# A change to a kernel

A Trainium2 kernel in Tile. Each change is traced through the code before it is run; then its result is given, and at the end why.

## The inputs

From the reference program:

~~~python
D_MODEL = 1024
BATCH = 1
SEQ = 2048
DEPTH = 1
MIX_WIDTH = D_MODEL
SB_WIDTH = D_MODEL // 2
SB_HEADS = 8
SB_HEAD_DIM = SB_WIDTH // SB_HEADS
POOL_WIDTH = MIX_WIDTH - SB_WIDTH
POOL_WINDOWS = (2, 4, 8, 16)
POOL_GROUPS = len(POOL_WINDOWS)
POOL_GROUP_DIM = POOL_WIDTH // POOL_GROUPS
IN_WIDTH = 3 * SB_WIDTH + POOL_WIDTH
D_FF = -(-8 * D_MODEL // (3 * 256)) * 256
Q_BLOCK = 128
N_MOD = 6
EPS = 1e-6
kernel_name = "hybrid_stickbreak_pool_block"
_drawn_inputs = setup_inputs
def setup_inputs(seed: int = 0) -> dict:
    key = jax.random.key(seed)
    ks = jax.random.split(key, 16)
    f32 = jnp.float32
    def nrm(k, shape, fan_in):
        return jax.random.normal(k, shape, f32) * fan_in ** -0.5
    def gain(k):
        return 1.0 + 0.05 * jax.random.normal(k, (DEPTH, D_MODEL), f32)
    return {
        "x": jax.random.normal(ks[0], (BATCH, SEQ, D_MODEL), f32),
        "c": jax.random.normal(ks[1], (BATCH, D_MODEL), f32),
        "w_cond": nrm(ks[2], (DEPTH, D_MODEL, N_MOD * D_MODEL), D_MODEL),
        "b_cond": 0.01 * jax.random.normal(ks[3], (DEPTH, N_MOD * D_MODEL), f32),
        "g_mix_pre": gain(ks[4]),
        "g_mix_post": gain(ks[5]),
        "w_in": nrm(ks[6], (DEPTH, D_MODEL, IN_WIDTH), D_MODEL),
        "w_pool": nrm(ks[7], (DEPTH, POOL_GROUPS, POOL_GROUP_DIM, POOL_GROUP_DIM), POOL_GROUP_DIM),
        "pool_scale": 1.0 + 0.1 * jax.random.normal(ks[8], (DEPTH, POOL_WIDTH), f32),
        "w_out": nrm(ks[9], (DEPTH, MIX_WIDTH, D_MODEL), MIX_WIDTH),
        "g_ffn_pre": gain(ks[10]),
        "g_ffn_post": gain(ks[11]),
        "w_gate": nrm(ks[12], (DEPTH, D_MODEL, D_FF), D_MODEL),
        "w_up": nrm(ks[13], (DEPTH, D_MODEL, D_FF), D_MODEL),
        "w_down": nrm(ks[14], (DEPTH, D_FF, D_MODEL), D_FF),
    }
def setup_inputs(seed=0):
    import zlib
    import numpy as np
    out = dict(_drawn_inputs(seed))
    spreads = {}
    factors = {'b_cond': 3.724}
    for name, (base, spread) in spreads.items():
        noise = np.random.default_rng([zlib.crc32(name.encode()), seed]).standard_normal(out[name].shape)
        drawn = base * np.exp(spread * noise) if base else spread * noise
        out[name] = __import__('jax').numpy.asarray(drawn.astype(out[name].dtype))
    for name, factor in factors.items():
        out[name] = (out[name] * factor).astype(out[name].dtype)
    return out
~~~

## The kernel

This version passes the check below. Parts that the changes do not touch are left out, as marked.

~~~python
import itertools
from contextlib import ExitStack
import concourse.bass as bass
import concourse.tile as tile
from concourse import mybir
from concourse.masks import make_identity
from concourse._compat import with_exitstack
F32 = mybir.dt.float32
F32R = mybir.dt.float32r
AF = mybir.ActivationFunctionType
ALU = mybir.AluOpType
ET = mybir.EngineType
PSUM = bass.MemoryType.PSUM
DRAM = bass.MemoryType.DRAM
P = 128
S = 2048
D = 1024
KC = D // P
HK = KC // 2
# ... lines 20 to 24 left out
NF = DFF // P
TB = 512
# ... lines 27 to 32 left out
FT = {"tr": 4, "gs": 3, "u4": 1, "gf": 1, "sr": 4, "s": 6, "u2": 2, "w320": 1, "u3": 2, "w321": 1, "p1": 1, "cu": 2}
PAIRS, HELD = 6, 4
HELD_AT = (20, 12)
RB = PAIRS - 1
# ... lines 37 to 39 left out
def block_kernel(ctx, tc, x, c, w_cond, b_cond, g_mix_pre, g_mix_post, w_in, w_pool,
# ... lines 41 to 43 left out
    of = out[0]
# ... lines 45 to 47 left out
    def raw(ap):
        return ap.bitcast(F32)
    def split(hi, lo, src, low=nc.vector):
        nc.scalar.copy(hi, src)
        low.tensor_tensor(lo, src, raw(hi), ALU.subtract)
    def rows(w):
        return w.rearrange("(kc p) n -> p kc n", p=P)
# ... lines 55 to 60 left out
    def open_pool(stack, name, bufs=1, side=None):
# ... lines 62 to 66 left out
        return dram.tile(shape, F32, tag=name, name=name)
# ... lines 68 to 76 left out
    lated = [dt(f"late{i}", [P, 4, P]) for i in range(4)]
    pd = [dt(f"pd{sb}", [P, NF // 2, 4, TB]) for sb in range(2)]
    td = {n: dt(f"td{n}", [P, NF // 2, TB]) for n in ("t1", "t2", "t3", "t4")}
# ... lines 80 to 90 left out
        for tag, bufs, words in tags:
# ... lines 92 to 94 left out
    fx = op = None
    def ft(tag, name, shape=(P, TB)):
        return fx.tile(list(shape), F32, tag=tag, bufs=FT[tag], name=name)
# ... lines 98 to 109 left out
            h32 = ft("tr", f"{name}_h{half}", (P, 4, P)) if pool is fx else pool.tile([P, 4, P], F32, tag="h32", bufs=8 if pool is op else 4, name=f"{name}_h{half}")
# ... lines 111 to 122 left out
    psp = ctx.enter_context(tc.tile_pool(name="ps1", bufs=2, space=PSUM, reuse_waits="tile"))
# ... lines 124 to 128 left out
    turn = [0]
# ... lines 130 to 182 left out
    def gate_part(acc, part, g_post, dst):
# ... lines 184 to 189 left out
        for half in range(2):
            cols = slice(half * TB, (half + 1) * TB)
# ... lines 192 to 246 left out
    def normed_rows(tb, j, xs=None):
# ... lines 248 to 265 left out
    def tokens(tb, k, cols=slice(0, TB)):
# ... lines 267 to 274 left out
    def put_tokens(tb, j, xs):
        hi, lo = ht[tb]
        cols = slice(j * P, (j + 1) * P)
# ... lines 278 to 297 left out
        pool, tag, bufs = (tokp, "e", 2) if tb < 2 else (wst, "e", 1)
# ... lines 299 to 307 left out
    def pool_ops(tb, ps, g):
# ... lines 309 to 325 left out
        prev, step, ahead, n = u, 1, 1, 0
        while step < win:
# ... lines 328 to 330 left out
            prev, step, ahead, n = cur, 2 * step, ahead + 2 * step, n + 1
# ... lines 332 to 346 left out
    def run_stores(pieces):
        for entry in list(waiting_stores):
# ... lines 349 to 366 left out
    def chunk_load(chunk, th, pair=None, w32=None):
        kind, m = chunk
        nm = f"w{kind}{m}_{th}"
        if w32 is None:
            w32 = wst.tile([P, KC, P], F32, tag="w32", name=f"{nm}_32")
# ... lines 372 to 385 left out
    def pieces(th, chunks, tasks, loaded):
# ... lines 387 to 393 left out
        for at in sorted(at for at in todo if at < 0):
            for n, part in todo[at]:
                loaded[n] = chunk_load(chunks[n], th)
        for i, (n, tb) in enumerate(tasks):
            kind, m = chunks[n]
# ... lines 399 to 420 left out
    def take_chunk(chunk, tb, ps):
        kind, m = chunk
        if kind == "u":
            ops = pool_ops(tb, ps, m)
# ... lines 425 to 428 left out
    def v_pieces(wvs, pool):
        for tb in (1, 0, 2, 3):
            for j in range(4):
# ... lines 432 to 434 left out
                cols = slice(j * P, (j + 1) * P)
# ... lines 436 to 450 left out
    def weave(main, sides):
        done = [0] * len(sides)
        for n, _ in enumerate(main):
            for i, (ops, first, every) in enumerate(sides):
                if n >= first + done[i] * every:
                    done[i] += 1
                    next(ops, None)
        for ops, _, _ in sides:
            for _ in ops:
# ... lines 460 to 499 left out
    def turn_rows(j):
        for half in range(2):
# ... lines 502 to 506 left out
            if half or j > 1:
                nc.scalar.copy(dst, src)
            else:
                nc.vector.tensor_copy(dst, src)
    def columns(ps, src, first=0, by=None, start=None):
        by = ones[0:src.shape[0], 0:1] if by is None else by
        for n in range(src.shape[-1] // P):
            nc.tensor.matmul(ps[:, first + n:first + n + 1], src[:, n * P:(n + 1) * P], by,
                             start=start is None or start and not n, stop=start is None or src is acc and n == 7)
# ... lines 516 to 523 left out
    def modulate(tb, kc, src, lows=()):
# ... lines 525 to 527 left out
        nc.scalar.activation(hi, src, AF.Identity, bias=b, scale=a)
# ... lines 529 to 534 left out
        nc.vector.tensor_tensor(lo, h32, raw(hi), ALU.subtract)
# ... lines 536 to 547 left out
    def first_products(n, tb, *ks, parts=(range(3),)):
        if (n, tb) not in first_ps:
            first_ps[n, tb] = first_banks.get((n, tb), z_ps)(f"first{n}_{tb}")
        ps = first_ps[n, tb]
        for some in parts:
# ... lines 553 to 567 left out
    nc.scalar.copy(row, sums[0:1, :])
    loaded += [chunk_load(chunks[n], 0) for n in range(2)]
    early1 = [row_load(1, j) for j in range(4)]
    loaded.append(chunk_load(chunks[2], 0, [tokp.tile([P, KC, P], F32R, tag="xs", name=f"third{n}") for n in "hl"], new_acc(1).rearrange("p (k n) -> p k n", k=KC)))
# ... lines 572 to 591 left out
    for j in range(1, 3):
        scales.append(normed_rows(1, j, early1[j]))
        scales.pop(0)()
    scales.pop(0)()
# ... lines 596 to 608 left out
        for some in blocks:
# ... lines 610 to 624 left out
    ps1 = psum("w0", 1, "am_columns1")
# ... lines 626 to 631 left out
    columns(ps1, acc, start=False)
# ... lines 633 to 641 left out
    loaded.append(chunk_load(chunks[3], 0, [tokp.tile([P, KC, P], F32R, tag="xt", name=f"fourth{n}") for n in "hl"]))
# ... lines 643 to 666 left out
    for n in range(3):
        for ks in ((4, 5), (6, 7)):
# ... lines 669 to 677 left out
            next(rest)
# ... lines 679 to 681 left out
    def v_weight_ops():
# ... lines 683 to 688 left out
        for j in range(4):
            cols = slice(j * P, (j + 1) * P)
            w32 = spare[:, j].rearrange("p (k n) -> p k n", k=KC)
            nc.sync.dma_start(w32, rows(w_in)[:, :, 2 * SBW + j * P:2 * SBW + (j + 1) * P])
            yield
            for part in range(4):
                ks = slice(2 * part, 2 * part + 2)
                split(wvs[1][:, ks, cols], wvs[2][:, ks, cols], w32[:, ks, :])
# ... lines 697 to 713 left out
    def out_weight_ops():
        w32 = hc.tile([P, KC, TB], F32, tag="hi", name="wo32")
        parts = hc.tile([P, 2, 4, TB], F32R, tag="lo", name="wo_parts")
        jobs = [(k, half) for k in (4, 5, 6, 7, 0, 1, 2, 3) for half in range(2)]
        def load(i):
            k, half = jobs[i]
            nc.sync.dma_start(w32[:, i % KC], w_out[k * P:(k + 1) * P, half * TB:(half + 1) * TB])
        def store(i):
            k, half = jobs[i]
            for l in range(2):
                nc.sync.dma_start(wod[k][l][:, half * TB:(half + 1) * TB], raw(parts[:, l, i % 4]))
        for i in range(4):
            load(i)
# ... lines 727 to 729 left out
        for i in range(len(jobs) + 1):
            if i < len(jobs):
                split(parts[:, 0, i % 4], parts[:, 1, i % 4], w32[:, i % KC], (nc.gpsimd, nc.vector)[i % 2])
                if jobs[i][0] < 4:
                    store(i)
            if i + 4 < len(jobs):
                load(i + 4)
# ... lines 737 to 752 left out
    def load_queries(qt, h, tb):
        hp, r = h // 2, slice(h % 2 * DH, (h % 2 + 1) * DH)
        for l in range(2):
            nc.sync.dma_start(raw(qt[l * DH:(l + 1) * DH]), qd[hp][tb][:, r, :].rearrange("l d t -> d l t"))
    def load_keys(kt, vt, h, sc):
        hp, r = h // 2, slice(h % 2 * DH, (h % 2 + 1) * DH)
        kv[h, sc] = kt, vt
        for l in range(2):
            nc.sync.dma_start(raw(kt[l * DH:(l + 1) * DH]), kd[hp][sc][l, r, :])
        nc.sync.dma_start(raw(vt), vd[sc][:, h, :].rearrange("(b p) e -> p b e", p=P))
# ... lines 763 to 787 left out
        h, tb, sc = u
# ... lines 789 to 801 left out
    def scan_step(u, i, pr, sg, L, nm):
        diag = u[1] == u[2]
        carry = carries.pop(i, None)
# ... lines 805 to 816 left out
        wss.setdefault(u, []).append(w)
    def turn_step(u, b):
        h, tb, sc = u
# ... lines 820 to 829 left out
    def values_step(u, b, wh, wl, lo0):
        h, tb, sc = u
# ... lines 832 to 840 left out
        if last:
            end = (h, tb) == (HEADS - 1, NTB - 1)
            o1 = (up if end else wsp).tile([P, TB], F32, tag="um" if end else "o1", bufs=2 if end else 1, name=f"o1_{h}_{tb}")
            nc.scalar.copy(o1, av)
            for part, dst in enumerate((mtd, mld)):
                (nc.scalar if end else nc.sync).dma_start(dst[tb][hp, j * DH:(j + 1) * DH, :], o1[part * DH:(part + 1) * DH])
    def unit_loads(u):
        h, tb, sc = u
# ... lines 849 to 852 left out
    for hp in range(4):
        chunks += [("q", hp), ("k", hp)]
        chunks += [("u", g) for g in {1: (0,), 3: (1, 2, 3)}.get(hp, ())]
    def fillers():
        yield from pieces(1, chunks, tasks, [first_filler])
        while urgent:
            urgent.pop(0)()
# ... lines 860 to 871 left out
    for _ in range(START // 2):
        next(fill)
# ... lines 874 to 879 left out
    def wo_load():
        nonlocal wo_next
        for l in range(2):
            nc.sync.dma_start(raw(wo[wo_next][l]), wod[wo_next][l])
# ... lines 884 to 891 left out
    def mix_load(T):
        tb, cols = T // 4, slice((T % 4) * P, (T % 4 + 1) * P)
        if T in SEQUENCE[:2]:
            m32, parts = wst.tile([P, KC, P], F32, tag="w32", name=f"m32_{T}"), (slice(0, KC),)
        else:
            if not m32s:
                m32s.append(op0.tile([P, KC, P], F32, tag="w32", name="m32"))
            m32, parts = m32s[0], (slice(0, HK), slice(HK, KC))
        if T in SEQUENCE[:2]:
            if not l32s:
                both = wst.tile([P, 2, TB], F32R, tag="e", bufs=1, name="l32s")
                l32s.extend(raw(both[:, n]).rearrange("p (k t) -> p k t", k=HK) for n in range(2))
            l32 = l32s.pop(0)
        else:
            l32 = wsp.tile([P, HK, P], F32, tag="o1", bufs=1, name=f"l32_{T}")
        nc.sync.dma_start(l32, mld[tb][:, :, cols].rearrange("k p t -> p k t"))
        for ks in parts:
            nc.sync.dma_start(m32[:, ks], mtd[tb][ks, :, cols].rearrange("k p t -> p k t"))
# ... lines 910 to 935 left out
    def mix_pieces(count):
        while products and count:
            if next(products[0], 0) == 0:
                products.pop(0)
            else:
                count -= 1
    waiting = []
    spent = 0.0
    for n in range(len(steps) + OFF):
        late_values = len(waiting) > LAG and waiting[0][0][1] == waiting[0][0][2] and waiting[0][1] == 0
        if len(waiting) > LAG and not late_values:
            values_step(*waiting.pop(0))
# ... lines 948 to 953 left out
        if len(scans) > 1 or n >= len(steps) and scans:
            scan_step(*scans.pop(0))
# ... lines 956 to 958 left out
        if late_values:
            values_step(*waiting.pop(0))
        goal = min(START, START // 2 + n) + (N_PIECES - START) * spent / (4 * sum(area[:END]))
        while fill is not None and taken < goal:
            taken += 1
            if next(fill, 0) == 0:
                fill = None
        if small and (n > len(steps) if fill is None and len(small) == 1 else n % POOL_EVERY == 0):
            run_small()
        for pool, here in ((hb, not wo and taken >= HB_FREE), (ha, len(wo) == 4 and fill is None)):
# ... lines 969 to 976 left out
        if n in FIRST_SPLITS:
            products.append(mix_products(*mix_split(*firsts.pop(0))))
# ... lines 979 to 982 left out
        elif n >= len(steps) - EARLY_PIECES and products:
# ... lines 984 to 991 left out
    ring = open_pool(ctx, "ring", bufs=RB)
    SBT = S // 2
    NTS = SBT // P
    HF = NF // 2
    used = [0]
    def operand(name):
        used[0] += 1
        pool = fx if fx is not None and used[0] % (RB + 1) == 0 else ring
        return [pool.tile([P, TB], F32R, tag=f"w{n}", bufs=1 if pool is fx else RB, name=f"{name}_{n}") for n in "hl"]
# ... lines 1001 to 1003 left out
    MAIN = ("t2", "t3", "t1", "t4", "b22")
    def split_by_bank(hi, lo, src):
        if low_ps is None:
            return split(hi, lo, src)
        nc.scalar.copy(hi, src)
        n = 1
        for d in src.shape[1:]:
            n *= d
        both = low_ps("rounded")[:, 0:n]
        if len(src.shape) == 3:
            both = both.rearrange("p (a b) -> p a b", a=src.shape[1])
        nc.scalar.copy(both, raw(hi))
        nc.vector.tensor_tensor(lo, src, both, ALU.subtract)
    def put(pair, cols, src, by=split):
        by(*(t[:, :, cols] for t in pair), src)
# ... lines 1019 to 1027 left out
    def inner_sums(y, i, low, high, by):
        cols = slice(i * P, (i + 1) * P)
        put(y["ya"], cols, low, by)
        yield
        put(y["y22"], cols, high[:, 2:4], by)
        yield
        (x11, x21), (x12, x22) = ((t[:, 0:2], t[:, 2:4]) for t in (low, high))
        nc.vector.tensor_tensor(x11, x12, x11, ALU.subtract)
        nc.gpsimd.tensor_tensor(x12, x22, x12, ALU.subtract)
        yield
        nc.gpsimd.tensor_tensor(x22, x22, x11, ALU.subtract)
        nc.gpsimd.tensor_tensor(x21, x21, x22, ALU.subtract)
        yield
        yield
        put(y["v32"], cols, high, by)
        yield
        put(y["v14"], cols, low, by)
# ... lines 1045 to 1048 left out
    ops, ys, opools = {}, {}, {}
# ... lines 1050 to 1056 left out
    def after_mix(T):
        pss = mixed.pop(T)
# ... lines 1059 to 1077 left out
    def ffn_rows(T, xt, x1):
        s2 = op.tile([P, 1], F32, tag="s2", name=f"s2_{T}")
        nc.scalar.activation(xt, x1, AF.Square, accum_out=s2)
        r2 = rstd_of(op, s2, f"fr{T}")
# ... lines 1082 to 1084 left out
        def scale():
            xs = ft("gf", f"x1s{T}", (P, D))
# ... lines 1087 to 1100 left out
        for kcs, h32 in modulated_t(pool or op, low_ps or f_ps, xs, mods["af"], mods["bf"], f"f{T}"):
            nc.sync.dma_start(h2d[T][:, kcs, :], h32)
            if i < HK and kcs.start == 0:
                if T < NTS:
                    held_rows[i] = h32
                else:
                    waiting_sums.append(inner_sums(ys["p1"], i, held_rows[i], h32, split))
    steps = []
# ... lines 1109 to 1131 stand in the diff
        half = TB // 2
        one, two = slice(0, half), slice(half, TB)
        def sum_tile(n):
            if n not in st:
                st[n] = ft("sr", f"{name}_{n}")
            return st[n]
        def s12():
            t, g, u = sum_tile("s12"), st["g"], st["u"]
            nc.gpsimd.tensor_tensor(t[:, one], u[:, one], u[:, two], ALU.add)
            nc.gpsimd.tensor_tensor(t[:, two], t[:, one], g[:, one], ALU.subtract)
        def s34():
            t, g, u = sum_tile("s34"), st["g"], st["u"]
            nc.gpsimd.tensor_tensor(t[:, one], g[:, one], u[:, one], ALU.subtract)
            nc.gpsimd.tensor_tensor(t[:, two], g[:, two], st["s12"][:, two], ALU.subtract)
        def step(w, part, v, vpart, bank, after, split_first=True):
            def split_w():
                if split_first:
                    pair = operand(f"{name}_{w}")
                    cols = two if w == "u" else slice(0, TB)
                    split_by_bank(*(t[:, cols] for t in pair), st[w][:, cols])
                    st[w + "r"] = [x.rearrange("p (k n) -> p k n", k=HK) for x in pair]
            def mm():
                st[bank] = (e_ps if bank in "de" else p_ps)(f"{bank}{name}")
                (wh, wl), (th, tl) = st[w + "r"], ys[p][v]
                mm3(st[bank], [((wh[:, 2 * part + k, :], wl[:, 2 * part + k, :]), (th[:, 2 * vpart + k, :], tl[:, 2 * vpart + k, :]))
                               for k in range(2)])
            return Step(1, split_w, mm, [(1, do) for do in after])
        def keep(kind, sb, t):
            nc.sync.dma_start(pd[sb][:, j, 2 * q + kind, :], t)
# ... lines 1161 to 1177 stand in the diff
        r = [step("g", 0, "ya", 0, "a", [take_p1]),
             step("s12", 0, "v14", 0, "e", [take_p5]),
             step("s12", 1, "v32", 1, "f", [take_p6], False),
             step("g", 1, "ya", 1, "b", [lambda: done(0, 0, st["b"], st["p1"])], False),
# ... lines 1182 to 1202 stand in the diff
        def s1():
# ... lines 1204 to 1210 stand in the diff
        def plus(tag, ps, rest):
            t = ft("tr" if turn_back else "gs" if tag == "u4" and kind == "u" and sb == j == 0 else tag, f"{tag}{name}")
            nc.vector.tensor_tensor(t, ps, rest, ALU.add)
            return t
        def first_two():
            return (px[sb, j][:, n + int(kind == "u")] for n in (0, 2))
        def take_p6(ps):
            st["u2"] = plus("u2", ps, next(first_two()))
        def take_p7(ps):
            st["u3"] = plus("u3", ps, st["u2"])
        def take_p5(ps):
            take(1, 1, ps, st["u3"])
            st["u4"] = plus("u4", ps, st["u2"])
        def step(w, t, after, late=1):
            def split_w():
                h, l = operand(f"{name}_{w}")
                (split if turn_back else split_by_bank)(h, l, st[w])
                st[w + "r"] = [x.rearrange("p (k n) -> p k n", k=HK) for x in (h, l)]
            def mm():
                st["ps", w] = ps = g_ps(f"{t}_{name}")
                (wh, wl), (th, tl) = st[w + "r"], ops[t]
# ... lines 1232 to 1234 left out
            s.take = [(late, lambda: after(st["ps", w]))]
            return s
        r = [step("s2", "t2", take_p6),
             step("s3", "t3", take_p7),
             step("s1", "t1", take_p5),
             step("a22", "t4", lambda ps: take(1, 0, ps, st["u3"]), 4 if turn_back else 1),
             step("s4", "b22", lambda ps: take(0, 1, ps, st["u4"]))]
# ... lines 1242 to 1254 stand in the diff
        if sb:
            t = opools["1"].tile([P, 4, TB], F32, tag="px", bufs=2, name=f"px1_{j}")
        elif j == 0:
            t = opools["0"].tile([P, 4, TB], F32, tag="y22", bufs=1, name="px0_0")
        else:
            t = opools["0b"].tile([P, 4, TB], F32, tag=("v32l", "v32h")[j % 2], bufs=1, name=f"px0_{j}")
        px[sb, j] = t
        nc.sync.dma_start(t, pd[sb][:, j])
    def gate_up(sb, j):
        ss = {}
        def take_gate(i, tb, ps, rest):
            s = ss[i, tb] = ft("s", f"s{sb}_{j}_{i}{tb}")
            nc.vector.tensor_tensor(s, ps, rest, ALU.add)
            nc.scalar.activation(s, s, AF.Silu)
        def keep(n, s):
            nc.sync.dma_start(ga[sb][n][:, j, :], s)
        def take_up(i, tb, ps, rest):
            s = ss[i, tb]
            u = ft("cu", f"cu{sb}_{j}_{i}{tb}")
# ... lines 1274 to 1280 stand in the diff
            def sums():
# ... lines 1282 to 1288 stand in the diff
                return
# ... lines 1290 to 1296 stand in the diff
                               ("t1", b22, b22, b11, ALU.subtract), ("t4", b21, b21, b11, ALU.subtract)):
            eng.tensor_tensor(t, x, y, op)
            yield n, t
    def down_sums(j):
        st = []
        def load():
            for i, n0 in ((j, 0), (j, TB), (j + HF, 0), (j + HF, TB)):
                st.append(ft("tr", f"wd{i}_{n0}"))
# ... lines 1305 to 1312 stand in the diff
        for n, tag in enumerate(tags):
            t = ft(tag, f"hs{sb}_{i}_{n}", (P, HK, P))
            half, k = n % 2, n // 2 * HK
            nc.sync.dma_start(t, h2d[sb * NTS + half * HK + i][:, k:k + HK, :])
            r.append(t)
        return r
    def second_operands():
        def load(i):
            r = []
            for T, tag in ((i, "gs"), (NTS + i, "cu")):
                r.append(ft(tag, f"y{T}_raw", (P, HK, P)))
                nc.sync.dma_start(r[-1], h2d[T][:, HK:KC, :])
            return r
# ... lines 1326 to 1328 left out
        nxt = load(0)
        put_h2(*late.pop(0), fx)
# ... lines 1331 to 1335 left out
        yield
        for i in range(HK):
            now, nxt = nxt, load(i + 1) if i + 1 < HK else None
            yield
            for _ in inner_sums(ys["p2"], i, *now, split_by_bank):
                yield
                yield
# ... lines 1343 to 1363 stand in the diff
    def rest_operands():
        ops["b22"] = pair_of(opools["0r"], "ya", "b22")
        ops["t4"] = pair_of(opools["0b"], "v14", "t4")
        loaded = {}
        for n, tags in (("b22", ("gs", "gs", "gs", "gf")), ("t4", ["tr"] * 4)):
            for i, tag in enumerate(tags):
                t = loaded[n, i] = ft(tag, f"{n}{i}_raw", (P, HK, P))
                nc.sync.dma_start(t, lated[i] if n == "t4" else h2d[HK + i][:, HK:KC, :])
        yield
        yield
        for n in ("b22", "t4"):
            for i in range(HK):
                put(ops[n], slice(i * P, (i + 1) * P), loaded[n, i])
                if i % 2:
                    yield
    def token_operands():
        raw = raw_tokens(["sr"] * 4, 1, 0)
        yield
        for i in range(HK):
            cols = slice(i * P, (i + 1) * P)
            put(ops["b22"], cols, raw[3])
            yield
            for n, t in combine(nc.gpsimd, *raw):
                yield
                put(ops[n], cols, t)
            if i + 1 < HK:
                raw = raw_tokens(["sr"] * 4, 1, i + 1)
                yield
    def down(sb, dn):
        st = {}
        slots = ["s"] * 4 + ["u2", "u2", "u3", "u3"]
        wd_rows = w_down.rearrange("(i j p) n -> i p j n", p=P, i=2)
        quads = []
        def start():
            st["gf"] = gf = ft("gf", f"gf{sb}", (P, D))
            nc.sync.dma_start(gf, gfd)
            st["ss"] = sumsq.rearrange("p (r h) -> p r h", h=2)
            for n in ("v", "u"):
                st[n] = [ft(slots.pop(0), f"y{sb}_{n}{i}") for i in range(HK)]
        def add_block(ps, i, j, g, w):
            cols = slice(i * P, (i + 1) * P)
            mm3(ps, [((g[0][:, cols], g[1][:, cols]), w)], first=j == 0, last=j == HF - 1)
        def phase(n, a, b, parts, held=0):
            if b[0] == "b":
                src = wd_rows[b[1] == "2"][:, :, (b[2] == "2") * TB:][:, :, 0:TB]
            else:
                src = td[b]
            ph = {}
            QF = 3 if n == "p1" else 4
            def chunk(j):
                name = f"{sb}{n}_{j}"
# ... lines 1415 to 1426 stand in the diff
                    ph["w", j] = t = ft("tr", f"w{name}")
                    nc.sync.dma_start(t, src[:, j, :])
                def split_gw():
                    pairs = []
                    for kind, s in (("g", ph["gq", j // QF][j % QF // 2][:, j % QF % 2, :]), ("w", ph["w", j])):
                        pair = operand(f"{kind}{name}")
                        split(*pair, s)
                        pairs.append(pair)
                    ph[j] = pairs
                def mm():
                    if j == 0:
                        ph["ps"] = [d_ps[sb](f"dn{sb}{n}_{i}") for i in range(HK)]
                    for i in range(HK):
                        add_block(ph["ps"][i], i, j, *ph[j])
                s = Step(2, split_gw, mm)
                if j % QF == 0:
                    s.ahead.append((5, load_g))
                s.ahead.append((5, load_w))
                if j == HF - 1:
                    s.take = [(1 + m + (i if n == "p3" and m < 2 else 2 * i), lambda i=i, f=f: f(i, ph["ps"][i]))
                              for i in range(HK) for m, f in enumerate(parts)]
                return s
            def held_load():
                for kind, rows_of in (("g", ga[sb][a]), ("w", src)):
                    ph[kind] = t = dn().tile([P, held, TB], F32, tag=f"{kind}k", bufs=1, name=f"{kind}k{sb}{n}")
                    nc.sync.dma_start(t, rows_of[:, HF - held:, :])
            def held_chunk(j):
                def split_gw():
                    ph[j] = [[dn().tile([P, TB], F32R, tag=f"{kind}k{l}", bufs=held, name=f"{kind}{sb}{n}_{j}{l}") for l in "hl"]
                             for kind in "gw"]
                    for kind, pair in zip("gw", ph[j]):
                        split(*pair, ph[kind][:, j - HF + held, :])
                s = Step(0, lambda: None, lambda: None)
                m = j - HF + held
                s.ahead.append((HELD_AT[1] + j - 2 * m, split_gw))
                if m == 0:
                    s.ahead.append((HELD_AT[0] + j, held_load))
                return s
            r = [held_chunk(j) if j >= HF - held else chunk(j) for j in range(HF)]
            if held:
                def tail(i):
                    def mm():
                        for j in range(HF - held, HF):
                            add_block(ph["ps"][i], i, j, *ph[j])
# ... lines 1471 to 1475 left out
                    return Step(0, lambda: None, mm, [(1, lambda i=i, f=f: f(i, ph["ps"][i])) for i, f in after])
# ... lines 1477 to 1482 left out
        def half_done(t, row, half, junk, eng=nc.gpsimd):
            square(t, row, half, junk)
            eng.tensor_tensor(t, t, st["gf"][:, half * TB:(half + 1) * TB], ALU.mult)
        def row_tile(tag, kind, row):
            if not sb:
                return ft(tag, f"{kind}{sb}_{row}{tag}")
            return dn().tile([P, TB], F32, tag=f"{kind}{tag}", bufs=NTS, name=f"{kind}{sb}_{row}{tag}")
        def fetch(row):
            st["x1", row] = [row_tile(tag, "x1b", row) for tag in ("cu", "s")]
            for half, t in enumerate(st["x1", row]):
                nc.sync.dma_start(t, x1d[sb * NTS + row][:, half * TB:(half + 1) * TB])
            if not sb:
                st["c", row] = c = ft("gs", f"cr{row}")
# ... lines 1496 to 1500 left out
        def store(row, half, src, queue):
            T = sb * NTS + row
            queue.dma_start(of[T * P:(T + 1) * P, half * TB:(half + 1) * TB], src)
        def last_finish(row, half, t, src, cut, queue=nc.sync):
# ... lines 1505 to 1511 left out
        def finish(row, c):
            r = st["ss"][:, row, 0:1]
            T = sb * NTS + row
# ... lines 1515 to 1522 left out
        def first_half(row, ps, rest):
            c = st["c", row] = row_tile("gs", "c", row)
# ... lines 1525 to 1534 left out
        def p1(i, ps):
            nc.scalar.copy(st["u"][i], ps)
# ... lines 1537 to 1565 left out
        def last_parts(kind, half, row):
            def total(i, ps):
                nc.vector.tensor_tensor(ps, ps, st[kind][i], ALU.add)
                square(ps, row(i), half, st[kind][i])
            def weigh(i, ps):
# ... lines 1571 to 1573 left out
                nc.vector.tensor_tensor(ps, ps, st["gf"][:, half * TB:(half + 1) * TB], ALU.mult)
            def bank(i, ps):
                last_finish(row(i), half, st[kind][i], ps, TB)
            def other(i, ps):
                c = st["c", row(i)]
                last_finish(row(i), 1 - half, c, c, *{HK - 2: (TB // 2, nc.scalar), HK - 1: (TB,)}.get(row(i), (0,)))
# ... lines 1580 to 1586 left out
        for n, a, b, parts in (
                ("p1", "a11", "b11", [p1]),
                ("p2", "a12", "b21", [p2, lambda i, ps: first_half_done(i, ps)]),
                ("p6", "s2", "t2", [p6]),
                ("p7", "s3", "t3", [p7]),
                ("p5", "s1", "t1", [p6, p5, p5_done]),
                ("p4", "a22", "t4", p4_parts),
                ("p3", "s4", "b22", p3_parts)):
            r += phase(n, a, b, parts, HELD if sb and n == "p3" else 0)
        r[0].ahead.append((0, start))
# ... lines 1597 to 1602 left out
    def halves():
        def switch():
            nonlocal ops, h2st
# ... lines 1606 to 1609 left out
            ops = new_ops(opools["1"], 1, MAIN)
# ... lines 1611 to 1615 left out
            g_ps, low_ps = (banks(1, 5, 4, 2, 6), None) if first else (banks(7, 3, 0, 1, 5, 6), banks(4, 2))
        r, at, left = [], {}, []
        for q in range(2):
            at[second_operands if q == 0 else main_operands] = len(r)
            for j in range(HF):
                s = inner(q, j)
                r += s[:1] + left + s[1:6]
# ... lines 1623 to 1630 stand in the diff
                if sb and j < 2:
                    s[0].ahead.append((0 if j == 0 else 5, lambda j=j: back(j == 0)))
                r += s[:1] + left + s[1:]
                left = []
            d = down(sb, lambda sb=sb: pools[sb])
            d[0].ahead.insert(0, (0, last if sb else switch))
            if sb == 0:
# ... lines 1638 to 1641 left out
    ahead = {}
    for n, s in enumerate(steps):
        for k, do in s.ahead:
            ahead.setdefault(max(n - k, -1), []).append(do)
    split_to = 0
    def split_up_to(n):
        nonlocal split_to
        while split_to < len(steps) and sum(s.pairs for s in steps[n:split_to + 1]) <= PAIRS:
# ... lines 1650 to 1654 left out
    def produce(T):
        nonlocal fx, split_to
        if T == SEQUENCE[-2]:
            ahead[-1].pop(0)()
# ... lines 1659 to 1668 left out
        if T == SEQUENCE[-1]:
            for _ in range(2):
                ahead[-1].pop(0)()
            hts.close()
            fx = open_pool(ctx, "fx", side="right")
            for tag, bufs in FT.items():
                if tag == "w320":
                    for l in "hl":
                        fx.tile([P, TB], F32R, tag=f"w{l}", bufs=1, name=f"first_w{l}")
                fx.tile([P, D if tag in ("gf", "w320", "w321") else TB], F32, tag=tag, bufs=bufs, name=f"first_{tag}")
            ahead[-1].pop(0)()
            opools["0r"] = open_pool(b22st, "opsr", side="right")
    for n, T in enumerate(SEQUENCE[:-1]):
        late.append((T, ffn_rows(T, *after_mix(T))))
        produce(SEQUENCE[n + 1])
        if len(late) > 1:
            put_h2(*late.pop(0))
# ... lines 1686 to 1689 left out
    def end_of_rows(n):
        if n == 0:
            put_h2(*late.pop(0))
# ... lines 1693 to 1696 left out
    takes, side, slow = {}, None, []
    for do in ahead.pop(-1):
        do()
    def next_side():
        nonlocal side
        if slow:
            if next(slow[0], 0) == 0:
                slow.pop()
        elif side is not None and (n < DENSE or n % 2) and next(side, 0) == 0:
            side = None
    for n, s in enumerate(steps):
        for do in ahead.get(n, []):
# ... lines 1709 to 1714 stand in the diff
                pass
            side = sides[n]()
        if n == 0:
            last_scale.append(ffn_rows(SEQUENCE[-1], *last_rows))
        for do in takes.pop(n, []):
            do()
        next_side()
        for k, do in s.take:
            takes.setdefault(n + k, []).append(do)
    for n in sorted(takes):
        for do in takes[n]:
            do()
# ... lines 1727 to 1731 left out
def kernel(**inputs):
# ... lines 1733 to 1737 left out
    for name in _INS:
        a = _np.ascontiguousarray(inputs[name])
        arrays[f"in_{name}_dram"] = a
        args.append(nc.dram_tensor(f"in_{name}_dram", a.shape, mybir.dt.from_np(a.dtype), kind="ExternalInput").ap())
    o = nc.dram_tensor("out_0_dram", _OUT[0], F32, kind="ExternalOutput").ap()
# ... lines 1743 to 1746 left out
~~~

## The check

Each version is built for the chip and then run in the instruction-level simulator with its race detector on. The run must end, and the outputs must be finite and agree with the reference within bounds. A version can fail by a data race, a semaphore race, a deadlock, NaN or inf, wrong values, a read of memory that it has not written, or a refusal by the build. The simulator fills memory that was never written with NaN and refuses most reads of bytes that still belong to an earlier tile. Tile gives a tile its slot at its first write; tiles of one tag take their slots in the order in which the code first writes them, while other ready work may be reordered; a deadlock over slots is found when the kernel is built.

## Change 1, to the kernel above

~~~diff
--- before.py
+++ after.py
@@ -1109,23 +1109,26 @@
     class Step:
         def __init__(self, pairs, split, mm, take=()):
             self.pairs, self.split, self.mm, self.take, self.ahead = pairs, split, mm, list(take), []
-    def quarters(w32):
-        return [w32[i][:, k:k + HK, :].rearrange("p k n -> p (k n)") for i in (0, 1) for k in (0, HK)]
+    def raw_tile(pool, n, name, shape):
+        tag = f"w32{int(n)}"
+        return ft(tag, f"{name}_32{int(n)}", shape) if pool is fx else pool.tile(list(shape), F32, tag=tag, bufs=1, name=f"{name}_32{int(n)}")
+    def raw_pair(pool, name, shape):
+        return [raw_tile(pool, n, name, shape) for n in range(2)]
+    def later(steps_on, do):
+        takes.setdefault(n + steps_on, []).append(do)
     def rows_of(src, k0, f):
         return rows(src)[:, k0:k0 + HK, f * P:(f + 1) * P]
     def inner(q, j):
         p = f"p{q + 1}"
         name = f"{p}_{j}"
+        m = HF * q + j
         st = {}
         def load():
-            m = HF * q + j
-            if m == 0 or m != 1 and (2 * HF - 1 - m) % 3 == 2:
-                w = ring.tile([P, 2, KC, P], F32, tag="w32", bufs=1, name=f"{name}_32").rearrange("p i k n -> p (i k n)")
-                st["g"], st["u"] = w[:, 0:TB], w[:, TB:2 * TB]
-                if m == 0:
-                    st["s12"], st["s34"] = w[:, 2 * TB:3 * TB], w[:, 3 * TB:]
+            turn = (2 * HF - 1 - m) % 4
+            if m == 0:
+                st["g"], st["u"], st["s12"], st["s34"] = (t[:, n] for t in raw_pair(ring, name, (P, 2, TB)) for n in range(2))
             else:
-                w = ft(f"w32{int(m == 1 or (2 * HF - 1 - m) % 3 == 0)}", f"{name}_32", (P, 2, TB))
+                w = raw_tile(ring if turn > 1 else fx, turn % 2 == 0, name, (P, 2, TB))
                 st["g"], st["u"] = w[:, 0], w[:, 1]
             for n, src in (("g", w_gate), ("u", w_up)):
                 nc.sync.dma_start(st[n].rearrange("p (k n) -> p k n", k=HK), rows_of(src, q * HK, j))
@@ -1161,17 +1164,21 @@
         def done(kind, sb, ps, rest):
             t = ft("s", f"{name}_c{kind}{sb}")
             nc.vector.tensor_tensor(t, ps, rest, ALU.add)
-            keep(kind, sb, t)
+            later(2, lambda: keep(kind, sb, t))
         def take_p1():
             st["p1"] = ft("p1", f"p1{name}")
             nc.scalar.copy(st["p1"], st["a"])
         def take_p5():
-            st["u4"] = ft("u4", f"u4{name}")
-            nc.scalar.copy(st["u4"], st["e"])
+            st["u4"] = t = ft("gf" if m and m % 2 == 0 else "u4", f"u4{name}")
+            if not q:
+                nc.scalar.copy(t, st["e"])
         def take_p6():
             st["u2"] = ft("u2", f"u2{name}")
             nc.vector.tensor_tensor(st["u2"], st["f"], st["p1"], ALU.add)
-            nc.gpsimd.tensor_tensor(st["u4"], st["u4"], st["u2"], ALU.add)
+            if q:
+                nc.vector.tensor_tensor(st["u4"], st["e"], st["u2"], ALU.add)
+            else:
+                nc.gpsimd.tensor_tensor(st["u4"], st["u4"], st["u2"], ALU.add)
         def take_p7():
             st["u3"] = ft("u3", f"u3{name}")
             nc.vector.tensor_tensor(st["u3"], st["h"], st["u2"], ALU.add)
@@ -1182,21 +1189,21 @@
              step("s34", 0, "v32", 0, "h", [take_p7, lambda: done(1, 1, st["e"], st["u3"])]),
              step("u", 1, "v14", 1, "i", [lambda: done(1, 0, st["i"], st["u3"])]),
              step("s34", 1, "y22", 0, "d", [lambda: done(0, 1, st["d"], st["u4"])], False)]
-        r[0].ahead = [(9, load), (5, s12), (4, s34)]
+        r[0].ahead = [({1: 9, 2: 12}.get(m, 14), load), (5 if m == 1 else 8, s12), (4 if m == 1 else 7, s34)]
         return r
     def matrix(kind, src, sb, j, take):
         name = f"{kind}{sb}_{j}"
         st = {}
         turn_back = sb == 1 and j == 0
-        def load():
-            if kind == "g":
-                w32 = ring.tile([P, 2, KC, P], F32, tag="w32", bufs=1, name=f"{name}_32")
-                w32 = [w32[:, i] for i in range(2)]
-            else:
-                w32 = [ft(f"w32{i}", f"{name}_32{i}", (P, KC, P)) for i in range(2)]
-            for i, f in enumerate((j, j + HF)):
-                (nc.scalar if turn_back else nc.sync).dma_start(w32[i], rows(src)[:, :, f * P:(f + 1) * P])
-            st["a11"], st["a12"], st["s1"], st["a22"] = quarters(w32)
+        def load(i):
+            f = j + i * HF
+            w32 = raw_tile(ring if kind == "g" else fx, i, name, (P, KC, P))
+            (nc.scalar if turn_back else nc.sync).dma_start(w32, rows(src)[:, :, f * P:(f + 1) * P])
+            st[("a11", "s1")[i]], st[("a12", "a22")[i]] = (w32[:, k:k + HK, :].rearrange("p k n -> p (k n)") for k in (0, HK))
+        def load0():
+            load(0)
+        def load1():
+            load(1)
         def s3():
             st["s3"] = ft("sr", f"{name}_s3")
             nc.gpsimd.tensor_tensor(st["s3"], st["a11"], st["s1"], ALU.subtract)
@@ -1204,7 +1211,7 @@
             nc.gpsimd.tensor_tensor(st["s1"], st["s1"], st["a22"], ALU.add)
         def s2():
             st["s2"] = ft("sr", f"{name}_s2")
-            nc.gpsimd.tensor_tensor(st["s2"], st["s1"], st["a11"], ALU.subtract)
+            nc.gpsimd.tensor_tensor(st["s2"], st["a22"], st["s3"], ALU.subtract)
         def s4():
             st["s4"] = ft("sr", f"{name}_s4")
             nc.gpsimd.tensor_tensor(st["s4"], st["a12"], st["s2"], ALU.subtract)
@@ -1242,13 +1249,14 @@
         r[0].take.append((2 if turn_back else 1, lambda: take(0, 0, *first_two())))
         if turn_back:
             r.insert(0, r.pop(3))
-            r[0].ahead = [(5, load), (3, s3), (3, s1), (2, s2), (1, s4)] if kind == "g" else [(7, load), (5, s3), (5, s1), (4, s2), (3, s4)]
+            ahead = ((7, load0), (5, load1), (3, s3), (2, s2), (2, s1), (1, s4)) if kind == "g" else ((8, load0), (7, load1), (4, s3), (4, s2), (3, s1), (2, s4))
         elif sb == j == 0:
-            r[0].ahead = [(12, load), (9, s3), (9, s1), (8, s2), (6, s4)] if kind == "g" else [(9, load), (5, s3), (5, s1), (5, s2), (4, s4)]
-        elif sb == 0 and j == 1 and kind == "g":
-            r[0].ahead = [(7, load), (6, s3), (6, s1), (5, s2), (4, s4)]
+            ahead = ((16, load0), (13, load1), (8, s3), (7, s2), (6, s1), (5, s4)) if kind == "g" else ((14, load0), (10, load1), (6, s3), (5, s2), (4, s1), (3, s4))
+        elif j == 1 and kind == "g":
+            ahead = ((10 if sb else 13, load0), (10 if sb else 8, load1), (6, s3), (5, s2), (4, s1), (3, s4))
         else:
-            r[0].ahead = [(11, load), (9, s3), (9, s1), (8, s2), (7, s4)]
+            ahead = ((11 if sb and j == 1 else 13, load0), (11, load1), (7, s3), (6, s2), (5, s1), (4, s4))
+        r[0].ahead = list(ahead)
         return r
     px = {}
     def first_products_load(sb, j):
@@ -1274,7 +1282,7 @@
             nc.vector.tensor_tensor(u, ps, rest, ALU.add)
             nc.gpsimd.tensor_tensor(s, s, u, ALU.mult)
             if (i, tb) != (0, 1):
-                keep({(0, 0): "a11", (1, 1): "a22", (1, 0): "a12"}[i, tb], s)
+                later(2, lambda: keep({(0, 0): "a11", (1, 1): "a22", (1, 0): "a12"}[i, tb], s))
                 return
             a11, a12, a22 = ss[0, 0], ss[1, 0], ss[1, 1]
             s3, s2, s4 = (ft("gs", f"g{n}{sb}_{j}") for n in ("s3", "s2", "s4"))
@@ -1282,7 +1290,7 @@
                 for n, t, x, y, op in (("s3", s3, a11, s, ALU.subtract), ("s1", s, s, a22, ALU.add),
                                        ("s2", s2, s, a11, ALU.subtract), ("s4", s4, a12, s2, ALU.subtract)):
                     nc.gpsimd.tensor_tensor(t, x, y, op)
-                    keep(n, t)
+                    later(2, lambda n=n, t=t: keep(n, t))
                     yield
             if j == HF - 1:
                 slow.append(sums())
@@ -1290,7 +1298,7 @@
             for _ in sums():
                 pass
         g, u = matrix("g", w_gate, sb, j, take_gate), matrix("u", w_up, sb, j, take_up)
-        g[0].ahead.insert(0, (6, lambda: first_products_load(sb, j)))
+        g[0].ahead.insert(0, (8, lambda: first_products_load(sb, j)))
         return g[:3] + u[:3] + g[3:] + u[3:] if sb == j == 0 else g + u
     def combine(eng, b11, b12, b21, b22):
         for n, t, x, y, op in (("t3", b12, b22, b12, ALU.subtract), ("t2", b11, b12, b11, ALU.add),
@@ -1305,8 +1313,8 @@
                 nc.sync.dma_start(st[-1], w_down[i * P:(i + 1) * P, n0:n0 + TB])
             st.append(combine(nc.gpsimd, *st))
         def one():
-            n, t = next(st[4])
-            nc.sync.dma_start(td[n][:, j, :], t)
+            k, t = next(st[4])
+            later(2, lambda: nc.sync.dma_start(td[k][:, j, :], t))
         return [load] + [one] * 4
     def raw_tokens(tags, sb, i):
         r = []
@@ -1343,21 +1351,25 @@
     def main_operands():
         for n, tag in (("t2", "ya"), ("t3", "v14"), ("t1", "v32")):
             ops[n] = pair_of(opools["0"], tag, n)
-        tags = ["gs"] * 3 + ["gf"]
+        tags = ["gs"] * 3 + ["cu"]
         raw = raw_tokens(tags, 0, 0)
         yield
         yield
         yield
         for i in range(HK):
             cols = slice(i * P, (i + 1) * P)
-            for n, t in combine(nc.gpsimd, *raw):
+            done = []
+            for n, t in itertools.chain(combine(nc.gpsimd, *raw), [(None, None)]):
+                if done:
+                    put(*done.pop(), split_by_bank)
+                if n == "t4":
+                    later(2, lambda i=i, t=t: nc.sync.dma_start(lated[i], t))
+                elif n:
+                    done.append((ops[n], cols, t))
                 yield
-                if n == "t4":
-                    nc.sync.dma_start(lated[i], t)
-                else:
-                    put(ops[n], cols, t, split_by_bank)
                 yield
             if i + 1 < HK:
+                yield
                 raw = raw_tokens(tags, 0, i + 1)
                 for _ in range(3):
                     yield
@@ -1415,12 +1427,7 @@
                 def load_g():
                     m = min(QF, HF - held - j)
                     quads.append(j)
-                    if len(quads) % 2:
-                        t = ring.tile([P, 4, TB], F32, tag="w32", bufs=1, name=f"g{name}")
-                        t = [t[:, 0:2], t[:, 2:4]]
-                    else:
-                        t = [ft(f"w32{i}", f"g{name}{i}", (P, 2, TB)) for i in range(2)]
-                    ph["gq", j // QF] = t
+                    ph["gq", j // QF] = t = raw_pair(ring if len(quads) % 2 else fx, f"g{name}", (P, 2, TB))
                     for i in range(0, m, 2):
                         nc.sync.dma_start(t[i // 2][:, 0:min(2, m - i)], ga[sb][a][:, j + i:j + min(m, i + 2), :])
                 def load_w():
@@ -1623,8 +1630,8 @@
                 left = s[6:]
         at[rest_operands] = len(r) - 2
         for i in range(HF):
-            for n, op in zip((0, 4, 6, 8, 10), down_sums(i)):
-                r[16 + 12 * i + n].ahead.append((0, op))
+            for n, op in zip((0, 6, 7, 8, 9), down_sums(i)):
+                r[8 + 13 * i + n].ahead.append((0, op))
         for sb in range(2):
             for j in range(HF):
                 s = gate_up(sb, j)
@@ -1709,6 +1716,9 @@
             do()
         s.ps = s.mm()
         end_of_rows(n)
+        if n > 1 and s.pairs == 1:
+            for do in takes.pop(n, []):
+                do()
         split_up_to(n)
         if n in sides:
             for _ in side or ():
~~~

### Trace

1. The diff, in order:
 - `raw_tile`/`raw_pair` replace ring tag `w32` (8 KiB) by ring tags `w320`, `w321`, beside the fx tags of the same names.
 - `later` queues work in `takes`.
 - `inner` picks pool and tag from `(2 * HF - 1 - m) % 4`.
 - `done`, `keep`, `one` and the `lated` store are issued two steps late.
 - `take_p5` uses tag `gf` for even m > 0. With q=1, VectorE adds bank `e` directly.
 - `matrix` loads halves separately, and s2 is now `a22 - s3`.
 - Lead distances change, and px loads move from 6 to 8 steps ahead.
 - `main_operands` uses `cu`, with each `put` delayed by one item.
 - `load_g` uses `raw_pair`.
 - `down_sums` sits at `8 + 13*i`.
 - Takes of one-pair steps run before `split_up_to`.

2. Space and sizes. D_FF = 2816, so NF = 22 and HF = 11. Old ring `w32` is 2*8*128*4 = 8192 bytes. The new tags are 4096 bytes each, since (P,KC,P) and (P,2,TB) both hold 1024 words. The fx tags were already reserved at width D. There is no growth.

3. Positions. `inner` has 7 steps. m=0 takes steps 0 to 5, and m ≥ 1 starts at 7m-1. m=21 starts at 146 and ends at 152, with its last product in `left`. gate_up(0,0) then puts g0 at 153, `left` at 154, g1 and g2 at 155 and 156, and u0 at 157. The largest `down_sums` index is 8+130+9 = 147, inside 153.

4. Does the order of `ahead[-1]` still match the pops in `produce`? m=0 gives load, s12, s34, all clamped to -1. m=1 at step 6 gives load at 6-9, clamped to -1. m=2 at 13 loads at 1. The three pops before fx opens take the ring load and two sums, and the fourth, after fx exists, takes m=1's fx load. It matches.

5. Raw slots in `inner`. m=1: turn 0, fx w321. m=2: turn 3, ring w320. m=3: turn 2, ring w321. m=4: fx w320. m=5: fx w321. m=21: fx w321. m=2 loads at step 1 over m=0's g/u. The u product is step 5, and six one-pair splits fit after n=0, so its split is already issued. m=3 loads at 6 over s12/s34 of m=0, last split for step 4. m=5 loads at 20, m=1's u product being 12. These close.

6. Handover to `matrix`. g load0 at 153-16 = 137 follows m=18 (u product 131). load1 at 140 follows m=19 (138). u load0 at 157-14 = 143 follows m=20 (145, split by n=140). u load1 is at 147 on fx w321, while m=21's u product is 152. After n=146 the splits reach 151, so the read of the old tile is written in the code after the new tile's DMA. Can that close a cycle? The release depends on all accessors, so the DMA waits for that split. The split needs the old u data, an operand pair freed by earlier products, and the rounding bank. None needs the new load. Other ready work may pass the blocked DMA, so the printed edges give a delay and no cycle. The body of `split_up_to` is partly left out.

7. Later loads. g(0,1) starts at 164: load0 at 151, after s4 at 148 has read a12; load1 at 156, after the a22 split for step 160 was issued at n=155. u(0,1) load1 at 158 follows the split for 162 issued at 157. g(0,2) load0 at 161 meets s4 of j=1 at 161, and the earlier step appends first. Turn back: the 21st quad is in ring, with p3 chunks j=4..7 at base-7 to base-4. Two-pair splits reach n+2, so j=5 is split at base-8 and j=7 at base-6, before load0 (base-7) and load1 (base-5). The fx halves clear the same way at base-3 and base-2.

8. Are sums written before their splits? Turn-back g: a22 and s2 are split after n=base-2, and s2 runs in `ahead` of base-2. s1 is split at base-1 and written at base-2. s4 is written at base-1 and split at base. Turn-back u writes s2 at u0-4, and its split follows that same step. Ordinary matrices split s2 at base-5, after s2 at -5 or earlier. Closed.

9. Algebra. Old s2 = (s1+a22)-a11. New s2 = a22-(a11-s1), which is equal. Every list has s3, then s2, then the in-place s1, so raw s1 is read first. Rounding differs only at fp32 level.

10. `take_p5`/`take_p6`. With q=1 nothing writes u4 until `take_p6` writes it from bank e and u2: VectorE, one PSUM input, legal. Bank e stays held because `done(1, 1, st["e"], ...)` reads it later. `gf` is used by m=2 to 20, one at a time, and `main_operands` no longer takes it. `rest_operands` takes it at 151, where at=153-2. m=20's last product is at 147, so its read comes before that.

11. Late binding. `later` reads the outer loop's `n`. `one` renames its own to `k`, and the `sums` lambda binds `n=n, t=t`. The `lated` lambda binds i and t. Popping `takes` twice at one n runs no entry twice, as `pop` removes the list it returns; entries added by `later` have key n+2.

12. Does the late store leave DRAM unread-safe? `down_sums` writes at offsets 6 to 9 and stores at 8 to 11, with the next load at 13, so four `tr` tiles suffice. For down(0), a11's last store is at -2 and its last quad loads at +4. a12's last store is at +1 and its first load at +6. pd's users are many steps later.

13. `main_operands`. `put` of t3 follows the computation of t2, which reads b12 and writes b11. `put` of t2 follows t1, which writes b22. `put` of t1 follows t4, which writes b21. No pending source is overwritten. Its yields total 3+40+12 = 55 from step 76, and t4 of i=3 comes at the 52nd call. If every step advances the side this ends by 131, before `lated` is read at 151. `DENSE` is left out: a small value would flush the generator there and leave that store too late.

14. Tag `s`. At most four gate tiles are live, and the previous j's stores are all issued by base+2, before the seventh tile is wanted at about base+4. Early takes move slot frees forward, and the takes' own first writes with them.

15. Forecast: no printed line yields a cycle, a wrong operand or an unwritten read. The riskiest access is the fx w321 load at 147, closed by the release depending on the split while that split does not need the load. The unseen `DENSE` is the second doubt.

Verdict before the run: it passes the check (chance of passing: 70 in 100).

### Result

The version passed the check. It also gave the right result on a Trainium2 chip.

## Why change 1 passed

A near version deadlocked:

~~~text
DeadlockException: Deadlock detected!
Tile b223_raw_15751 (needed by I-15752, InstDMACopy from kernel.py::1384) is waiting for a slot of tag 'gf' of pool 'fx' (bufs=1); all of that tag's slots are held by u4p2_10_15704.
Tile g0_1_321_15860 (needed by I-15861, InstDMACopy from kernel.py::1202) is waiting for a slot of tag 'w321' of pool 'ring' (bufs=1); all of that tag's slots are held by g0_0_321_15549.
Tile u0_1_321_15916 (needed by I-15917, InstDMACopy from kernel.py::1202) is waiting for a slot of tag 'w321' of pool 'fx' (bufs=1); all of that tag's slots are held by u0_0_321_15658.
[cut]
~~~

From that version to this one:

~~~diff
--- before.py
+++ after.py
@@ -1122,7 +1122,7 @@
         p = f"p{q + 1}"
         name = f"{p}_{j}"
+        m = HF * q + j
         st = {}
         def load():
-            m = HF * q + j
             turn = (2 * HF - 1 - m) % 4
             if m == 0:
@@ -1170,5 +1170,5 @@
             nc.scalar.copy(st["p1"], st["a"])
         def take_p5():
-            st["u4"] = t = ft("u4" if j % 2 else "gf", f"u4{name}") if q or j else ft("u4", f"u4{name}")
+            st["u4"] = t = ft("gf" if m and m % 2 == 0 else "u4", f"u4{name}")
             if not q:
                 nc.scalar.copy(t, st["e"])
@@ -1190,5 +1190,4 @@
              step("u", 1, "v14", 1, "i", [lambda: done(1, 0, st["i"], st["u3"])]),
              step("s34", 1, "y22", 0, "d", [lambda: done(0, 1, st["d"], st["u4"])], False)]
-        m = HF * q + j
         r[0].ahead = [({1: 9, 2: 12}.get(m, 14), load), (5 if m == 1 else 8, s12), (4 if m == 1 else 7, s34)]
         return r
@@ -1718,4 +1717,7 @@
         s.ps = s.mm()
         end_of_rows(n)
+        if n > 1 and s.pairs == 1:
+            for do in takes.pop(n, []):
+                do()
         split_up_to(n)
         if n in sides:
~~~

The handover that the message names first is that of fx tag `gf`, which has one slot. `rest_operands` starts at step 151 and loads `b223_raw` there. In the passing version, `"gf" if m and m % 2 == 0 else "u4"` gives `gf` to m=20. The last product of m=20 is step 147 and its `done(0, 1, st["d"], st["u4"])` runs at 148, before the load is written. m=21 is odd, so it uses tag `u4`. Its last product is step 154 and its final read is 155. The next user of tag `u4`, `take_p5` of matrix g(0,0), comes at 157.

The near version chose by `j % 2`. With q=1, j=10 that gives `gf` to `u4p2_10`, and the message shows exactly that tile holding the slot `b223_raw` wants. The load is written at 151, four steps before the holder's last read. It also put m=10 and m=11 both in `gf`.

The rule behind the wait is from the message and the check: tiles of one tag take their slots at first write, in code order, so `b223_raw` waits until the one `gf` slot is released; that becomes a deadlock only if the holder's last read needs something that itself waits for that load. The rest of the cycle is cut. Likely the b22 splits, written before that read, hold something it needs. The early takes changed too, and no run separates them from the tag rule. The `w321` waits are likely downstream.

The trace in hindsight. The forecast was right. Step 10 decided it: `gf` serves even m from 2 to 20, `main_operands` gave it up, and m=20's last product at 147 precedes step 151. It did not spell out that m=21, read at 155, must stay off `gf`; that is the near version's failure. Step 6 rested on the partly left-out `split_up_to` and step 13 on the left-out `DENSE`. The pass settles both doubts for this build: the `w321` wait closes no cycle, and `lated` is stored before it is read. The chip run gave the right result as well.

To carry over. When a scratch tile alternates between a shared single-slot tag and its own, count the parity across the whole sequence, including where an outer index restarts. Then check that the last holder's final read is written before the next phase's first write to that tag.
